# A change to a kernel

A Trainium2 kernel in Tile. Each change is traced through the code before it is run; then its result is given, and at the end why.

## The inputs

From the reference program:

~~~python
D_MODEL = 1024
BATCH = 1
SEQ = 1024
DEPTH = 1
DEC_BATCH = 1
DEC_SEQ = 1024
PAST_LEN = 128
HEAD_DIM = 64
N_HEADS = 8
N_KV = 2
GROUP = N_HEADS // N_KV
ATT_WIDTH = N_HEADS * HEAD_DIM
KV_WIDTH = N_KV * HEAD_DIM
GM_HEADS = 8
GM_HD = 64
GM_WIDTH = GM_HEADS * GM_HD
MIX_WIDTH = ATT_WIDTH + GM_WIDTH
IN_WIDTH = ATT_WIDTH + 2 * KV_WIDTH + 2 * GM_WIDTH
BLK = 128
WINDOW = 128
CHUNK = 128
N_BUCKETS = 32
MAX_DIST = 128
D_FF = int(math.ceil(8 * D_MODEL / 3 / 256) * 256)
EPS = 1e-6
NEG = -1e30
kernel_name = "hymba_style_window_gqa_gmlp_encoder"
_drawn_inputs = setup_inputs
def setup_inputs(seed: int = 0) -> dict:
    key = jax.random.key(seed)
    ks = jax.random.split(key, 20)
    f = jnp.float32
    nrm = lambda k, shape, s: jax.random.normal(k, shape, f) * s
    L = DEPTH
    return {
        "x_prompt": nrm(ks[0], (BATCH, SEQ, D_MODEL), 1.0),
        "x_sample": nrm(ks[1], (DEC_BATCH, DEC_SEQ, D_MODEL), 1.0),
        "rel_bias_table": nrm(ks[2], (N_BUCKETS, N_HEADS), 0.5),
        "norm1": 1.0 + nrm(ks[3], (L, D_MODEL), 0.05),
        "w_in": nrm(ks[4], (L, D_MODEL, IN_WIDTH), D_MODEL ** -0.5),
        "q_gain": 1.0 + nrm(ks[5], (L, HEAD_DIM), 0.05),
        "k_gain": 1.0 + nrm(ks[6], (L, HEAD_DIM), 0.05),
        "sink": nrm(ks[7], (L, N_HEADS), 0.5),
        "v_gain": 1.0 + nrm(ks[8], (L, GM_WIDTH), 0.05),
        "w_s": nrm(ks[9], (L, GM_HEADS, CHUNK, CHUNK), CHUNK ** -0.5),
        "b_s": 1.0 + nrm(ks[10], (L, GM_HEADS, CHUNK), 0.1),
        "attn_out_gain": 1.0 + nrm(ks[11], (L, ATT_WIDTH), 0.05),
        "gmlp_out_gain": 1.0 + nrm(ks[12], (L, GM_WIDTH), 0.05),
        "w_o": nrm(ks[13], (L, MIX_WIDTH, D_MODEL), MIX_WIDTH ** -0.5),
        "norm2": 1.0 + nrm(ks[14], (L, D_MODEL), 0.05),
        "w_gate": nrm(ks[15], (L, D_MODEL, D_FF), D_MODEL ** -0.5),
        "w_up": nrm(ks[16], (L, D_MODEL, D_FF), D_MODEL ** -0.5),
        "w_down": nrm(ks[17], (L, D_FF, D_MODEL), D_FF ** -0.5),
    }
def setup_inputs(seed=0):
    import zlib
    import numpy as np
    out = dict(_drawn_inputs(seed))
    spreads = {}
    factors = {'sink': 64.0, 'v_gain': 3.129, 'b_s': 3.565}
    for name, (base, spread) in spreads.items():
        noise = np.random.default_rng([zlib.crc32(name.encode()), seed]).standard_normal(out[name].shape)
        drawn = base * np.exp(spread * noise) if base else spread * noise
        out[name] = __import__('jax').numpy.asarray(drawn.astype(out[name].dtype))
    for name, factor in factors.items():
        out[name] = (out[name] * factor).astype(out[name].dtype)
    return out
~~~

## The kernel

This version passes the check below. Parts that the changes do not touch are left out, as marked.

~~~python
import math
from contextlib import ExitStack
import concourse.bass as bass
import concourse.tile as tile
from concourse import mybir
from concourse.masks import make_identity
from concourse._compat import with_exitstack
F32 = mybir.dt.float32
F32R = mybir.dt.float32r
F16 = mybir.dt.float16
AF = mybir.ActivationFunctionType
ALU = mybir.AluOpType
AX = mybir.AxisListType
P = 128
D = 1024
KD = D // P
NT = 16
TS = 8
NH = 8
NKV = 2
HD = 64
AW = 512
GW = 512
# ... lines 24 to 28 left out
GROUP = 4
# ... lines 30 to 44 left out
def plan_order(steps):
    seen = {}
    keys = []
    for n, (fn, _) in enumerate(steps):
        i = seen[fn.__name__] = seen.get(fn.__name__, -1) + 1
        keys.append((WHEN[fn.__name__][i] if WHEN else 0, n))
    return [n for _, n in sorted(keys)]
@with_exitstack
def kernel_body(
    ctx: ExitStack,
    tc: tile.TileContext,
    xn: bass.AP,
    xT: bass.AP,
    w_in: bass.AP,
    w_o: bass.AP,
    wg: bass.AP,
    wu: bass.AP,
    wd: bass.AP,
# ... lines 63 to 68 stand in the diff
):
    nc = tc.nc
    cp = ctx.enter_context(tc.tile_pool(name="cp", bufs=1))
    sm = ctx.enter_context(tc.tile_pool(name="sm", bufs=4))
    big = ctx.enter_context(tc.tile_pool(name="big", bufs=4))
    k4p = ctx.enter_context(tc.tile_pool(name="k4p", bufs=1))
# ... lines 75 to 81 stand in the diff
        return big.tile(list(shape), dt, tag="h16", name=name)
    def small(name, w, bufs=2, dt=F32):
        return sm.tile([P, w], dt, tag=f"s_{name}", name=name, bufs=bufs)
    def mm(name, shape):
        return psm.tile(list(shape), F32, tag="mm", name=name)
    def xx(name, shape):
        return psx.tile(list(shape), F32, tag="xx", name=name)
    def split_gain16(hi, lo, src, gain):
        nc.scalar.mul(hi, src, gain)
        nc.vector.scalar_tensor_tensor(lo, src, gain, hi, ALU.mult, ALU.subtract)
    load = nc.sync.dma_start
    store = nc.sync.dma_start
    ident = cp.tile([P, P], F32, name="ident")
    make_identity(nc, ident)
    nhalf = cp.tile([P, 16], F32, name="nhalf")
    nc.gpsimd.memset(nhalf, -0.5)
    pm = cp.tile([P, 2], F32, name="pm")
    nc.gpsimd.memset(pm[:, 0:1], -0.5)
    nc.gpsimd.memset(pm[:, 1:2], 0.5)
    onec = cp.tile([P, P], F32, name="onec")
    nc.gpsimd.memset(onec, 1.0)
    cst = cp.tile([P, 3 * KD + 2 * NH + 2], F32, name="cst")
    nc.sync.dma_start(cst, consts)
# ... lines 105 to 111 stand in the diff
    nc.vector.tensor_scalar(gsign, gprod, 0.0, -2.0, ALU.is_ge, ALU.mult)
    nc.vector.tensor_scalar_add(gsign, gsign, 1.0)
    nc.vector.tensor_mul(gprod, gprod, gsign)
    nc.vector.tensor_scalar_mul(gprod, gprod, -1.0 / math.sqrt(HD))
# ... lines 116 to 118 left out
    skc = cp.tile([P, NH], F32, name="skc")
    nc.vector.tensor_scalar(skc, sks, -1.0, SINK_CLAMP, ALU.mult, ALU.add)
    def rsqrt_mean(name, ms, w, eps, up=1.0):
        t = small(name + "_e", w)
        if up == 1.0:
            nc.vector.tensor_scalar_add(t, ms, eps)
        else:
            nc.vector.tensor_scalar(t, ms, eps, up**-2, ALU.add, ALU.mult)
        r = small(name + "_r", w)
        nc.gpsimd.tensor_tensor(r, t, nhalf[:, :w], ALU.pow)
        return r
    mix_a = [dr.tile([P, AW], F32, name=f"mix_a{t}") for t in range(NT)]
    xh_d = [dr.tile([P, 2, KD, P], F16, name=f"xh_d{t}") for t in range(NT)]
    gv_d = [dr.tile([P, GW], F32, name=f"gv_d{t}") for t in range(NT)]
# ... lines 133 to 139 stand in the diff
    rstd1 = [rstd_all[:, t : t + 1] for t in range(NT)]
    w_in_v = w_in.rearrange("(k p) c -> p k c", p=P)
    steps = []
    wq16 = h16("wq16", (P, 2, KD, 512), F16)
    misc = h16("misc", (P, 4096), F32)
    kv16 = misc[:, 0:2048].bitcast(F16).rearrange("p (z k c) -> p z k c", z=2, k=KD)
    ws16 = misc[:, 2048:3072].bitcast(F16).rearrange("p (z h c) -> p z h c", z=2, h=NH)
# ... lines 147 to 157 left out
    T = {}
# ... lines 159 to 161 left out
    def lazy(key, make):
        if key not in T:
            T[key] = make()
        return T[key]
    def tabs_rows():
        tabs = T["tabs"] = cp.tile([NKV * 16 + 1, NH], F32, name="tabs")
# ... lines 168 to 180 left out
    def warm_fill():
        T["warm"] = k4("S", "warm", (P, 512), F16)
        nc.vector.memset(T["warm"], 0.0)
    def warm_mm():
        ps = xx("ps_warm", [P, 512])
        for _ in range(8):
            nc.tensor.matmul(ps, T["warm"][:, 0:P], T["warm"], start=True, stop=True)
    def x0_load(k):
        xs = lazy(("xs0", k // 2), lambda: k4("XL", f"xs_s{k}", (P, 2, GROUP, P)))
        load(xs[:, k % 2], xT[0:GROUP, :, k, :].rearrange("t p j -> p t j"))
    def x0_hi(k):
        hi = lazy(("xh0", k // 2), lambda: k4("M", f"xh_s{k}", (P, 2, GROUP, P), F32R))
        nc.scalar.copy(hi[:, k % 2], T["xs0", k // 2][:, k % 2])
    def x0_lo(k):
        lo = lazy(("xl0", k // 2), lambda: k4("L", f"xl_s{k}", (P, 2, GROUP, P), F32R))
        hi = T["xh0", k // 2][:, k % 2]
        nc.vector.tensor_sub(lo[:, k % 2], T["xs0", k // 2][:, k % 2], hi.bitcast(F32))
    def wq_load(k):
        raw = lazy(("wqr", k // 2), lambda: k4("L", f"wqr{k}", (P, 2, AW)))
        load(raw[:, k % 2], w_in_v[:, k, 0:AW])
    def wq_raw(k):
        return T["wqr", k // 2][:, k % 2]
    def wq_hi(k):
        wt = T["wqt", k] = k4("S", f"wqt{k}", (P, 2, AW), F32R)
        nc.scalar.mul(wt[:, 0], wq_raw(k), g1s[:, k : k + 1])
# ... lines 206 to 301 left out
    def x16_mm(ps, x, w, ks):
        for k in ks:
            xh, xl = x[:, 0, k, :], x[:, 1, k, :]
# ... lines 305 to 349 left out
    def qkv_hi(k, kv):
        dst, src = (kv16, wkv_raw(k)) if kv else (wq16, wq_raw(k))
        nc.scalar.mul(dst[:, 0, k], src, g_of(S_QKV, k))
    def qkv_lo(k, kv):
        dst, src = (kv16, wkv_raw(k)) if kv else (wq16, wq_raw(k))
# ... lines 355 to 366 left out
    def g_load(z, n):
        src = w_in_v[:, 2 * n : 2 * n + 2, gc0[z] : gc0[z] + GW]
# ... lines 369 to 371 left out
        else:
            dst = g_block(z)[:, 2 * n + 2 : 2 * n + 4].rearrange("p k z c -> p k (z c)").bitcast(F32)
# ... lines 374 to 412 left out
    kT, vS, qT, live = {}, {}, {}, {}
# ... lines 414 to 422 left out
    def kv_mm(t, j):
# ... lines 424 to 429 left out
        for k in ks:
            xh, xl = x0(k, t)
# ... lines 432 to 437 left out
    def q_out(t):
        pq = pq0[t] if t < GROUP else T["pq", t]
        qk = qk_tile(t)
        dst = qk[:, 0:AW].rearrange("p (j v d) -> p v j d", v=NKV, d=HD)
        src = pq.rearrange("p (v j d) -> p v j d", v=NKV, d=HD)
# ... lines 443 to 469 left out
    def qk_sum(t):
        ss = T["ss", t] = small("qk_ss", 10)
# ... lines 472 to 483 left out
        nc.tensor.transpose(T["pk", t], T["qk", t][:, AW:640], ident)
# ... lines 485 to 487 left out
            nc.tensor.transpose(T["pt", t][:, j, :], T["qk", t][:, j * P : (j + 1) * P], ident)
# ... lines 489 to 497 left out
        nc.vector.scalar_tensor_tensor(k[:, 1, ks], T["pk", t], kg, k[:, 0, ks], ALU.mult, ALU.subtract)
# ... lines 499 to 506 left out
    def score_mm(t, hp):
        s = t // TS
        lo_b, nb, _ = band(t)
        W = nb * P
# ... lines 511 to 518 left out
    def score_out(t, hp, v):
        _, nb, off = band(t)
# ... lines 521 to 553 left out
    def p_hi(t, hp):
        W = band(t)[1] * P
        ph = T["ph", t, hp] = k4("M", f"ph{t}_{hp}", (P, 2, 2, W), F16)
        nc.scalar.copy(ph[:, 0], T["sc", t, hp][:, :, :W])
    def p_lo(t, hp):
        W = band(t)[1] * P
        ph = T["ph", t, hp]
        nc.vector.tensor_sub(ph[:, 1], T["sc", t, hp][:, :, :W], ph[:, 0])
    def p_turn(t, hp):
        W = band(t)[1] * P
        pT = T["pT", t, hp] = k4("L" if hp in (0, 3) else "M", f"pT{t}_{hp}", (P, 2, 2, W), F16)
        dst = pT.rearrange("p c j (b q) -> p (c j b) q", q=P)
        load(dst, T["ph", t, hp].rearrange("p c j w -> p (c j w)"), transpose=True)
    def pv_mm(t, hp, v):
        if ("po", t) not in T:
            T["po", t] = mm(f"po{t}", [P, NH, HD])
        lo_b, nb, _ = band(t)
# ... lines 571 to 689 left out
    def wo_gain_mm():
        T["psw"] = xx("ps_w", [P, KD])
        nc.tensor.matmul(T["psw"], onec, wss, start=True, stop=True)
    def wo_gain_add():
        tot = T["wtot"] = small("m", 1)
        nc.vector.tensor_reduce(tot, T["psw"], AX.X, ALU.add)
        nc.vector.tensor_scalar_add(tot, tot, 1e-37)
    def wo_gain_pow():
        r = T["wr"] = small("den", 1)
# ... lines 699 to 705 left out
    def wo_tiles(i):
        if i not in wo:
            wo[i] = [k4("M" if i < 4 else "L", f"wo{i}{c}", (P, 4, 512), F16) for c in "hl"]
        return wo[i]
    def wo_load(k, j):
        r = T["wraw", k, j] = k4("XN", f"wr{k + 4 * j}", (P, 2, 512))
        load(r, w_o[(k + 4 * j) * P : (k + 4 * j + 1) * P, :].rearrange("p (z d) -> p z d", z=2))
    def wo_mul(k, j):
        r = T["wraw", k, j]
        nc.scalar.mul(r, r, wgain[:, k + 4 * j : k + 4 * j + 1])
    def wo_block(k, i):
        return T["wraw", k, i // 2][:, i % 2]
    def wo_hi(k, i, b):
        nc.scalar.copy(wo_tiles(i)[0][:, k, :], wo_block(k, b))
# ... lines 720 to 722 left out
    def wo_sub(k, dst, a, b):
        nc.vector.tensor_sub(wo_block(k, dst), wo_block(k, a), wo_block(k, b))
    def wo6_load(z):
        st = T["wo6", z] = k4("XN", f"wq_{z}", (P, 2, 512))
        r0 = (4 + 2 * z) * P
        load(st, w_o[r0 : r0 + 2 * P, 512:D].rearrange("(k p) d -> p k d", p=P))
    def wo6_hi(k):
        nc.scalar.mul(wo_tiles(6)[0][:, k, :], T["wo6", k // 2][:, k % 2], wgain[:, 4 + k : 5 + k])
    def wo6_lo(k):
        w = wo_tiles(6)
        nc.vector.scalar_tensor_tensor(
            w[1][:, k, :], T["wo6", k // 2][:, k % 2], wgain[:, 4 + k : 5 + k], w[0][:, k, :], ALU.mult, ALU.subtract
        )
    EARLY = [(0, 0), (0, 1), (1, 0), (1, 1)]
    kss = cp.tile([P, 8], F32, name="kss")
    winvs, wsc = {}, {}
    n2r = cp.tile([P, 2], F32, name="n2_r")
    def norm_pair(name, total, mul, width=1):
        e = cp.tile([P, 2 * width], F32, name=name + "_e")
        r = cp.tile([P, 2 * width], F32, name=name + "_r")
        for j in range(2):
            nc.vector.tensor_scalar(e[:, j : j + 1], total, mul, 1e-37, ALU.mult, ALU.add)
        nc.gpsimd.tensor_tensor(r, e, pm, ALU.pow)
        return r
    def n2_sum():
        T["n2ss"] = small("m", 1)
        nc.scalar.activation(small("sums", KD), n2g, AF.Square, accum_out=T["n2ss"])
    def n2_mm():
        T["ps_n2"] = xx("ps_n2", [P, 1])
        nc.tensor.matmul(T["ps_n2"], onec, T["n2ss"], start=True, stop=True)
    def n2_add():
        e = T["n2e"] = small("den", 2)
        for j in range(2):
# ... lines 756 to 763 stand in the diff
        load(T["es", i], (wg, wu)[m][2 * p + i % 2].rearrange("p k c -> p (k c)"))
    def early_sum(i):
        nc.scalar.activation(T["es", i], T["es", i], AF.Square, accum_out=kss[:, i : i + 1])
    es_er = cp.tile([P, 2, 4], F32, name="es_er")
    for j, key in enumerate(EARLY):
        wsc[key], winvs[key] = es_er[:, 1, j : j + 1], es_er[:, 0, j : j + 1]
    def early_mm():
        T["ps_es"] = xx("ps_es", [P, 4, 2])
        nc.tensor.matmul(T["ps_es"], onec, kss, start=True, stop=True)
    def early_add():
        e = es_er[:, 0]
        nc.vector.tensor_reduce(e, T["ps_es"], AX.X, ALU.add)
        nc.vector.tensor_scalar(e, e, W_NORM**-2, 1e-37, ALU.mult, ALU.add)
    def early_pow():
        nc.gpsimd.tensor_tensor(es_er[:, 1], es_er[:, 0], nhalf[:, 0:4], ALU.pow)
    def early_out():
        e, r = es_er[:, 0], es_er[:, 1]
        nc.vector.tensor_mul(e, e, r)
        nc.vector.tensor_scalar_mul(e, e, n2r[:, 1:2])
    pairs = [(s * TS + q, s * TS + q + 4) for s in range(2) for q in range(4)]
    def mix_load(n, j, z):
        t = pairs[n][j]
        if ("mix", t) not in T:
            T["mix", t] = k4("XL", f"mix{t}")
        load(T["mix", t][:, z * 512 : (z + 1) * 512], (mix_a, mix_g)[z][t])
    def res_load(n, j):
        t = pairs[n][j]
        T["xr", t] = k4("XN", f"xr{t}")
        load(T["xr", t], xn[t])
    def mix_turn(n, j, z):
        t = pairs[n][j]
        pt = T["pm", n, 2 * j + z] = xx(f"pm{t}_{z}", [P, 4, P])
        for c in range(4):
            k = z * 4 + c
            nc.tensor.transpose(pt[:, c, :], T["mix", t][:, k * P : (k + 1) * P], ident)
    def o_sc(n):
        if ("osc", n) not in T:
            T["osc", n] = h16(f"sc{n}", (P, 8, 4, P), F32)
        return T["osc", n]
    def o_ops(n, i):
        if ("omo", n, i // 2) not in T:
            T["omo", n, i // 2] = k4("S", f"mo{n}_{i // 2}", (P, 2, 2, 4, P), F16)
        tl = T["omo", n, i // 2][:, i % 2]
        return tl[:, 0], tl[:, 1]
# ... lines 808 to 811 left out
    def mo_hi(n, i):
        nc.scalar.copy(o_ops(n, i)[0], o_src(n, i))
    def mo_lo(n, i):
        hi, lo = o_ops(n, i)
        nc.vector.tensor_sub(lo, o_src(n, i), hi)
    def mo_copy(n):
        nc.scalar.copy(o_sc(n)[:, 0], T["pm", n, 2])
    def mo_comb(n, c):
# ... lines 820 to 822 left out
        elif c == 2:
            nc.vector.tensor_sub(s2, s1, T["pm", n, 0])
        elif c == 3:
# ... lines 826 to 828 left out
    def o_product(n, i, part):
        bank = "abacdcd"[i]
        if i in (0, 1, 3, 4) and part == 0:
            T["w", n, bank] = mm(f"w{bank}{n}", [P, 512])
        ps, first, last = T["w", n, bank], i in (0, 1, 3, 4), True
        hi, lo = o_ops(n, i)
        for k in (2 * part, 2 * part + 1):
            wh, wl = wo[i][0][:, k, :], wo[i][1][:, k, :]
            more = dict(skip_group_check=not first)
            nc.tensor.matmul(ps, hi[:, k, :], wh, start=first and k == 0, stop=False, **more)
            nc.tensor.matmul(ps, hi[:, k, :], wl, start=False, stop=False, **more)
            nc.tensor.matmul(ps, lo[:, k, :], wh, start=False, stop=last and k == 3, **more)
    def o_flat(n, i):
        return o_sc(n)[:, i].rearrange("p a b -> p (a b)")
    def o_u2(n):
        nc.scalar.copy(o_flat(n, 5), T["w", n, "a"])
    def o_p7(n):
        nc.scalar.copy(o_flat(n, 6), T["w", n, "c"])
    def o_p5(n):
        nc.scalar.copy(o_flat(n, 7), T["w", n, "d"])
    def o_comb(n, c):
# ... lines 850 to 852 left out
        elif c == 1:
            nc.vector.tensor_add(p7, p7, u2)
        elif c == 2:
            nc.vector.tensor_add(o_flat(n, 0), T["w", n, "c"], u2)
        elif c == 3:
            nc.vector.tensor_add(p7, p7, p5)
        else:
            nc.vector.tensor_add(u2, T["w", n, "d"], u2)
    def o_done(n, j, z):
        x = T["xr", pairs[n][j]]
# ... lines 863 to 868 stand in the diff
        xs = T["x1", t] = k4("L", f"xs{t}")
        ms = T["ms1", t] = small("x_ms", 1)
        nc.scalar.activation(xs, T["xr", t], AF.Square, scale=1.0 / 32.0, accum_out=ms)
    def x1_eps(t):
# ... lines 873 to 959 stand in the diff
        p = visits[v][0]
        w = (wg, wu)[m]
        raws[key] = []
        for c in range(2):
            r = k4(tag or ("XL", "XN")[m], f"raw{v}_{m}_{c}", (P, KD, P))
            load(r, w[2 * p + c])
            raws[key].append(r)
    junk_e = []
    def square_sum(src, acc):
        if not junk_e:
            junk_e.append(k4("XN", "junk_e"))
        nc.scalar.activation(junk_e[0], src, AF.Square, accum_out=acc)
    def key_sum(key):
        ss = small("mx", 2)
        for c in range(2):
            square_sum(raws[key][c].rearrange("p k c -> p (k c)"), ss[:, c : c + 1])
        wsc[key] = ss
    def key_scale(key):
        p, m = key
        ss = wsc[key]
        ps = xx(f"pks{p}_{m}", [P, 2])
        nc.tensor.matmul(ps, onec, ss, start=True, stop=True)
        tot = small("m", 1)
        nc.vector.tensor_reduce(tot, ps, AX.X, ALU.add)
        e = small("den", 2)
        for j in range(2):
            nc.vector.tensor_scalar(e[:, j : j + 1], tot, W_NORM**-2, 1e-37, ALU.mult, ALU.add)
        r = small(("f", "sums")[m], 2)
        nc.gpsimd.tensor_tensor(r, e, pm, ALU.pow)
        iv = small(("rs", "v_ms")[m], 1)
        nc.vector.tensor_mul(iv, r[:, 1:2], n2r[:, 1:2])
        wsc[key], winvs[key] = r[:, 0:1], iv
    def raw_blocks(key):
        r0, r1 = raws[key]
        return r0[:, 0:4, :], r0[:, 4:8, :], r1[:, 0:4, :], r1[:, 4:8, :]
    def prep_comb(key, i, z):
        nm = "_".join(map(str, key))
        a11, a12, a21, a22 = raw_blocks(key)
        if (key, i // 2) not in ssum:
            ssum[key, i // 2] = k4("S", f"{('ss', 'st')[i // 2]}{nm}", (P, 2, 4, P))
        dst = ssum[key, i // 2]
        if i == 1 and z == 0:
            nc.vector.tensor_add(dst[:, 0], a21, a22)
        elif i == 1:
            nc.vector.tensor_sub(dst[:, 1], dst[:, 0], a11)
        elif z == 0:
            nc.vector.tensor_sub(dst[:, 0], a11, a21)
        else:
            nc.vector.tensor_sub(dst[:, 1], a12, ssum[key, 0][:, 1])
    def prep_src(key, i):
        a11, a12, _, a22 = raw_blocks(key)
# ... lines 1011 to 1013 left out
    def prep_hi(key, i):
        nm = "_".join(map(str, key))
        if (key, "t", i // 2) not in wops:
            wops[key, "t", i // 2] = k4("M", f"op{nm}_{i}", (P, 2, 2, 4, P), F16)
        op = wops[key, i] = wops[key, "t", i // 2][:, i % 2]
        nc.scalar.mul(op[:, 0], prep_src(key, i), wsc[key])
    def prep_lo(key, i):
        op = wops[key, i]
        nc.vector.scalar_tensor_tensor(op[:, 1], prep_src(key, i), wsc[key], op[:, 0], ALU.mult, ALU.subtract)
    def prep_op(key, i):
        if i in (1, 3):
            prep_comb(key, i, 0)
            prep_comb(key, i, 1)
        prep_hi(key, i)
        prep_lo(key, i)
    def product(key, s, i, ps, first, last):
        op = wops[key, i]
        th, tl = tops[s, i]
        for k in range(4):
            more = dict(skip_group_check=not first)
            nc.tensor.matmul(ps, op[:, 0, k, :], th[:, k, :], start=first and k == 0, stop=False, **more)
            nc.tensor.matmul(ps, op[:, 0, k, :], tl[:, k, :], start=False, stop=False, **more)
# ... lines 1036 to 1038 left out
    def last_step(i):
        for fn in last.get(i, ()):
            fn()
    asum = [cp.tile([P, 2 * NP], F32, name=f"asum{s}") for s in range(2)]
    wdss = cp.tile([P, NF], F32, name="wdss")
    def wd_sum(c):
# ... lines 1045 to 1072 stand in the diff
        key = (v, m)
        nm = f"{v}_{m}_{s}"
        bank = (mm, xx)[m]
        iv = winvs[key]
        if m == 0:
            gates[s, p] = [k4("S", f"g{s}_{p}_{c}", (P, 2, 512)) for c in range(2)]
        g0, g1 = gates[s, p]
        ua = k4("S", f"ua{nm}", (P, 2, 512))
        ub = k4("S", f"ub{nm}", (P, 2, 512))
        u2, p7, p5 = ua[:, 0], ub[:, 0], ub[:, 1]
        nxt = (v + 1, 0)
# ... lines 1084 to 1133 stand in the diff
            nc.vector.scalar_tensor_tensor(g, src, iv, g, ALU.mult, ALU.mult)
        out_ = gate if m == 0 else up
        pa = bank(f"pa{nm}", [P, 512])
        product(key, s, 0, pa, True, True)
        nc.scalar.copy(u2, pa)
# ... lines 1139 to 1148 left out
        nc.scalar.copy(p7, pc)
# ... lines 1150 to 1152 left out
        nc.scalar.copy(p5, pd)
# ... lines 1154 to 1166 left out
        if m == 1:
            del gates[s, p]
            for c, g in ((1, g1), (0, g0)):
                col = slice(2 * p + c, 2 * p + c + 1)
                square_sum(g.rearrange("p a b -> p (a b)"), asum[s][:, col])
            sa = k4("S", f"sa{s}_{p}", (P, 2, 512))
            sb = k4("S", f"sb{s}_{p}", (P, 2, 512))
# ... lines 1174 to 1178 left out
            for i, a in enumerate(acts):
                store(act_d[i][:, p, s, :], a)
    def add(fn, *args):
        steps.append((fn, args))
    def scale(j):
        for fn in (scale_mm, scale_add, scale_pow, scale_out):
            add(fn, j)
    def x_norm(t):
        for fn in (xn_load, xn_sum, xn_eps, xn_pow):
# ... lines 1188 to 1193 left out
        for fn in (x_hi, x_lo, x_turn, x_store):
# ... lines 1195 to 1199 left out
        for fn in (k_out, v_hi, v_lo, qk_sq, qk_sum, qk_pow, qk_scale, k_turn, q_turn, k_hi, k_lo, q_hi, q_lo):
            add(fn, t)
    def attention(t):
        for hp in range(4):
# ... lines 1204 to 1211 left out
        for fn in (sink_arg, sink_exp, inv_sum):
            add(fn, t)
        for hp in range(4):
            for v in range(NKV):
                add(pv_mm, t, hp, v)
        for fn in (o_out, o_sq, o_eps, o_pow, o_scale, o_store):
# ... lines 1218 to 1244 left out
        for fn in (x0_hi, x0_lo, wq_hi, wq_lo):
            add(fn, k)
        for part in range(3):
# ... lines 1248 to 1297 left out
    for fn in (ws_hi, ws_lo, vg_sum, vg_add, vg_pow, vg_out):
# ... lines 1299 to 1308 left out
    def wo_prep(k):
# ... lines 1310 to 1315 left out
        for dst, a, b in ((0, 1, 0), (1, 3, 1), (3, 3, 0), (2, 2, 3)):
            add(wo_sub, k, dst, a, b)
# ... lines 1318 to 1321 left out
        for fn in (gm_load, gm_y, gm_sq, gm_eps, gm_pow, gm_norm, gm_hi, gm_lo, gm_mm, gm_s):
# ... lines 1323 to 1327 left out
        for fn in (gu_out, gu_mul, gu_sq, gu_eps, gu_pow, gu_scale, gu_store):
# ... lines 1329 to 1336 left out
        if n in (6, 8, 10, 12):
            wo_prep((n - 6) // 2)
    for z in range(2):
        add(wo6_load, z)
# ... lines 1341 to 1347 stand in the diff
            for z in range(2):
                add(mix_load, n, j, z)
                add(mix_turn, n, j, z)
        for j in range(2):
            add(res_load, n, j)
        add(mo_copy, n)
        for i, c in ((0, None), (2, None), (5, 1), (3, 3), (4, None), (1, 2), (6, 4)):
            if c is not None:
                add(mo_comb, n, c)
# ... lines 1357 to 1382 stand in the diff
            for part in range(2):
                add(o_product, n, i, part)
            if i == 0:
                add(o_u2, n)
            elif i == 1:
                add(o_comb, n, 0)
            elif i == 2:
                add(o_done, n, 0, 0)
            elif i == 3:
                add(o_p7, n)
            elif i == 4:
                add(o_p5, n)
                add(o_comb, n, 1)
            elif i == 5:
# ... lines 1397 to 1401 left out
            else:
                add(o_comb, n, 4)
                add(o_done, n, 0, 1)
                x1_norm(t)
# ... lines 1406 to 1414 stand in the diff
    for fn in (early_mm, early_add, early_pow, early_out):
        add(fn)
    add(load_raw, (0, 0), "S")
    add(load_raw, (0, 1))
    for i in range(7):
        if i in (1, 3):
            add(prep_comb, (0, 0), i, 0)
            add(prep_comb, (0, 0), i, 1)
        add(prep_hi, (0, 0), i)
# ... lines 1424 to 1431 stand in the diff
    def all_sum(name, cols, mul):
        w = cols.shape[1]
        ps = xx(f"ps{name}", [P, w])
        nc.tensor.matmul(ps, onec, cols, start=True, stop=True)
        tot = cp.tile([P, 1], F32, name=name + "_t")
        nc.vector.tensor_reduce(tot, ps, AX.X, ALU.add)
        return norm_pair(name, tot, mul)
    wds = []
    blocks = [p for p, ss in visits if 1 in ss]
    def load_wd(p):
        if p < 4:
            if p % 2 == 0:
                wds.append(h16(f"wd{p}", (P, 2, 2, 2, 512), F32))
# ... lines 1445 to 1447 left out
        else:
            parts = [k4("L" if p < 10 else "M", f"wd{p}_{j}", (P, 2, 512)) for j in range(2)]
        for j in range(2):
            c = 2 * blocks[p] + j
            load(parts[j], wd[c * P : (c + 1) * P, :].rearrange("p (z d) -> p z d", z=2))
# ... lines 1453 to 1456 left out
    def act_scale(s):
        asc[s] = all_sum(f"asr{s}", asum[s], A_NORM**-2)
        dinv[s] = cp.tile([P, 1], F32, name=f"dinv{s}")
        nc.vector.tensor_mul(dinv[s], asc[s][:, 1:2], wdr[0][:, 1:2])
    def down_prep(i, p, late=None):
        st = k4("XL", f"as{i}_{p}", (P, 2, 512))
        load(st, act_d[i][:, blocks[p]])
        if i == 0:
            load_wd(p)
        x1, x2 = wblk[p][0][:, 0], wblk[p][0][:, 1]
        x3, x4 = wblk[p][1][:, 0], wblk[p][1][:, 1]
        a = k4("S", f"a{i}_{p}", (P, 2, 2, 512), F16)
        w = {0: x1, 2: x3, 3: x2, 5: x3, 4: x1, 6: x4}.get(i)
        if i == 1:
            wt = k4("M", f"wt{p}", (P, 512))
            w = wt
            nc.vector.tensor_sub(x1, x2, x1)
            nc.vector.tensor_sub(w, x4, x1)
            nc.vector.tensor_sub(x3, x3, w)
        elif i == 3:
            nc.vector.tensor_sub(w, x4, x2)
        wop = k4("M", f"wop{i}_{p}", (P, 2, 512), F16)
# ... lines 1479 to 1481 left out
        if late is None:
# ... lines 1483 to 1488 left out
    def down_mm(banks, group, first, last, more, which=(0, 1)):
        for b in range(8):
# ... lines 1491 to 1493 left out
            cs = slice(q * P, (q + 1) * P)
# ... lines 1495 to 1515 left out
    def y_load(i):
# ... lines 1517 to 1519 left out
        else:
            pairs = [k4("XN" if c < 3 else "S", f"y{i}_{c}", (P, 2, 512)) for c in range(4)]
# ... lines 1522 to 1533 left out
    for fn in late:
# ... lines 1535 to 1540 left out
    for n, (i, p) in enumerate(steps):
# ... lines 1542 to 1547 left out
        if p == 0 and not more:
            banks = [(mm, xx)[b // 4](f"pd{i}_{b}", [P, 512]) for b in range(8)]
        if n == len(steps) - 2:
            held = ops
        else:
            group = [held, ops] if n == len(steps) - 1 else [ops]
            down_mm(banks, group, p == 0 and not more, p == NP - 1, more)
        if i in corner and p == 2:
            ys = y_load(i)
        if i in (4, 5, 6) and p == 6:
            for b in range(8):
                src = (vb if i == 4 else ub)[:, b]
                nc.vector.scalar_tensor_tensor(ys[b], src, dinv[b // 4], ys[b], ALU.mult, ALU.add)
        if p < NP - 1:
            continue
        if i == 3:
            vb = h16("vb", (P, 8, 512), F32)
        for b in range(8):
            u, ps = ub[:, b], banks[b]
            if i == 0:
                nc.scalar.copy(u, ps)
            elif i == 1:
                nc.vector.tensor_add(u, ps, u)
            elif i == 3:
                nc.vector.tensor_add(vb[:, b], ps, u)
            else:
                t, sl = rows_of(b, i)
                nc.vector.scalar_tensor_tensor(ys[b], ps, dinv[b // 4], ys[b], ALU.mult, ALU.add)
                store(out[t][:, sl], ys[b])
_OUT_SHAPE = (NT, P, D)
# ... lines 1578 to 1593 left out
def _layout(inputs):
    import numpy as np
    a = {k: np.asarray(v) for k, v in inputs.items()}
    x = np.concatenate([a["x_prompt"], a["x_sample"]], axis=1).reshape(NT, P, D)
    xT = x.reshape(NT, P, KD, P).transpose(0, 3, 2, 1)
    def cols(w):
        return w[0].reshape(KD, P, NF, P).transpose(2, 1, 0, 3)
    def per_part(v):
        return v.reshape(-1, P).T
    both = [np.concatenate([a[k]] * 2, axis=1).reshape(P, 1) for k in ("q_gain", "k_gain")]
    sink = np.broadcast_to(a["sink"].reshape(1, NH), (P, NH))
    gains = np.concatenate([a["attn_out_gain"], a["gmlp_out_gain"]], axis=1)
    consts = [per_part(a["norm1"]), per_part(gains), per_part(a["norm2"]), sink, a["b_s"][0].T, *both]
    consts = np.concatenate(consts, axis=1)
    arrays = [
# ... lines 1609 to 1612 left out
        ("wg", cols(a["w_gate"])),
        ("wu", cols(a["w_up"])),
        ("wd", a["w_down"][0]),
# ... lines 1616 to 1621 stand in the diff
    return [(n, np.ascontiguousarray(v)) for n, v in arrays]
def kernel(**inputs):
    import concourse.bacc as _bacc
# ... lines 1625 to 1631 stand in the diff
        args.append(
            nc.dram_tensor(f"in_{name}_dram", a.shape, _mybir.dt.from_np(a.dtype), kind="ExternalInput").ap()
        )
# ... lines 1635 to 1638 left out
    y = r.results[0]["out_0_dram"].reshape(2, 1, TS * P, D)
    return y[0], y[1]
~~~

## The check

Each version is built for the chip and then run in the instruction-level simulator with its race detector on. The run must end, and the outputs must be finite and agree with the reference within bounds. A version can fail by a data race, a semaphore race, a deadlock, NaN or inf, wrong values, a read of memory that it has not written, or a refusal by the build. The simulator fills memory that was never written with NaN and refuses most reads of bytes that still belong to an earlier tile. Tile gives a tile its slot at its first write; tiles of one tag take their slots in the order in which the code first writes them, while other ready work may be reordered; a deadlock over slots is found when the kernel is built.

## Change 1, to the kernel above

~~~diff
--- before.py
+++ after.py
@@ -63,6 +63,7 @@
     wsT: bass.AP,
     consts: bass.AP,
     vg: bass.AP,
+    n2: bass.AP,
     tab: bass.AP,
     onehot: bass.AP,
     out: bass.AP,
@@ -75,7 +76,7 @@
     psm = ctx.enter_context(tc.tile_pool(name="psm", bufs=4, space=bass.MemoryType.PSUM))
     psx = ctx.enter_context(tc.tile_pool(name="psx", bufs=4, space=bass.MemoryType.PSUM))
     dr = ctx.enter_context(tc.tile_pool(name="dr", bufs=1, space=bass.MemoryType.DRAM))
-    slots = {"L": 12, "M": 8, "XL": 3, "XN": 3, "S": 9}
+    slots = {"L": 12, "M": 8, "XL": 4, "XN": 4, "S": 11}
     def k4(tag, name, shape=(P, D), dt=F32):
         return k4p.tile(list(shape), dt, tag=tag, name=name, bufs=slots[tag])
     def h16(name, shape=(P, KD, 512), dt=F32R):
@@ -105,7 +106,6 @@
     g1s, gos, n2g = (cst[:, n * KD : (n + 1) * KD] for n in range(3))
     sks, bss = (cst[:, 3 * KD + n * NH : 3 * KD + (n + 1) * NH] for n in range(2))
     qgs, kgs = (cst[:, 3 * KD + 2 * NH + n : 3 * KD + 2 * NH + n + 1] for n in range(2))
-    n2s = cp.tile([P, KD], F32, name="n2s")
     gains = cp.tile([P, 4], F32, name="gains")
     qg, kg, gprod, gsign = (gains[:, n : n + 1] for n in range(4))
     nc.vector.tensor_mul(gprod, qgs, kgs)
@@ -133,7 +133,7 @@
     gu_d = {t: dr.tile([P, GW], F32, name=f"gu_d{t}") for t in AHEAD}
     mix_g = [dr.tile([P, GW], F32, name=f"mix_g{t}") for t in range(NT)]
     x1_d = [dr.tile([P, D], F32, name=f"x1_d{t}") for t in range(NT)]
-    t_d = [[dr.tile([P, 4, 512], F32, name=f"t_d{s}_{i}") for i in range(7)] for s in range(2)]
+    nat_d = [[dr.tile([512, 2 - j // 3, 2, 512], F16, name=f"nat_d{s}_{j}") for j in range(4)] for s in range(1)]
     act_d = [dr.tile([P, NF // 2, 2, 512], F32, name=f"act_d{i}") for i in range(7)]
     row_d = dr.tile([NH, 512], F32, name="row_d")
     rstd_all = cp.tile([P, NT], F32, name="rstd_all")
@@ -756,8 +756,11 @@
             nc.vector.tensor_scalar(e[:, j : j + 1], T["ps_n2"], H_NORM**-2, 1e-37, ALU.mult, ALU.add)
     def n2_pow():
         nc.gpsimd.tensor_tensor(n2r, T["n2e"], pm, ALU.pow)
+    def n2_load():
+        T["n2row"] = k4("XL", "n2row")
+        nc.sync.dma_start(T["n2row"], n2.to_broadcast([P, D]))
     def n2_out():
-        nc.vector.tensor_scalar_mul(n2s, n2g, n2r[:, 0:1])
+        nc.vector.tensor_scalar_mul(T["n2row"], T["n2row"], n2r[:, 0:1])
     def early_load(i):
         p, m = EARLY[i // 2]
         T["es", i] = k4("XL", f"es{i}")
@@ -863,6 +866,7 @@
         src = {(0, 0): T["w", n, "a"], (1, 0): o_flat(n, 0), (1, 1): o_flat(n, 6), (0, 1): o_flat(n, 5)}[j, z]
         sl = slice(z * 512, (z + 1) * 512)
         nc.vector.scalar_tensor_tensor(x[:, sl], src, winv, x[:, sl], ALU.mult, ALU.add)
+    r1s = cp.tile([P, TS], F32, name="r1s")
     def x1_store(t):
         store(x1_d[t], T["xr", t])
     def x1_sq(t):
@@ -873,87 +877,104 @@
         e = T["e1", t] = small("x_e", 1)
         nc.vector.tensor_scalar_add(e, T["ms1", t], EPS)
     def x1_pow(t):
-        r = T["r1", t] = small("a_r", 1)
+        r = T["r1", t] = r1s[:, t - TS : t - TS + 1] if t >= TS else small("a_r", 1)
         nc.gpsimd.tensor_tensor(r, T["e1", t], nhalf[:, :1], ALU.pow)
     def x1_scale(t):
-        nc.scalar.mul(T["x1", t], T["xr", t], T["r1", t])
-    B11, T2, B21, T3, T1, T4, B22 = range(7)
-    def h2_turn(t, z):
-        pt = T["ph2", t, z] = xx(f"ph{t}_{z}", [P, 4, P])
-        for j in range(4):
-            k = z * 4 + j
-            nc.tensor.transpose(pt[:, j, :], T["x1", t][:, k * P : (k + 1) * P], ident)
-    def h2_out(t, z):
-        if ("hf", t) not in T:
-            T["hf", t] = k4("L", f"hf{t}", (P, KD, P))
-        for j in range(4):
-            k = z * 4 + j
-            nc.scalar.mul(T["hf", t][:, k, :], T["ph2", t, z][:, j, :], n2s[:, k : k + 1])
+        nc.vector.scalar_tensor_tensor(T["x1", t], T["xr", t], T["r1", t], T["n2row"], ALU.mult, ALU.mult)
     def h2_cs(t):
         s, i = divmod(t, TS)
         q = i % 4
         return s, slice(q * P, (q + 1) * P)
-    def h2_store(t, z):
+    def h2_block(t, i):
+        if i in (0, 2):
+            return T["x1", t][:, 256 * i : 256 * i + 512]
+        if i == 6:
+            return T["x1", t + 4][:, 512:D]
+        return T["hc", t, int(i == 3 or i == 5)][:, int(i in (1, 5))]
+    def h2_comb(t, c):
+        b11, b21 = (T["x1", t][:, 512 * z : 512 * z + 512] for z in range(2))
+        b12, b22 = (T["x1", t + 4][:, 512 * z : 512 * z + 512] for z in range(2))
+        dst = lazy(("hc", t, c // 2), lambda: k4("L", f"hc{t}_{c // 2}", (P, 2, 512)))[:, c % 2]
+        if c == 0:
+            nc.vector.tensor_sub(dst, b12, b11)
+        elif c == 1:
+            nc.vector.tensor_sub(dst, b22, T["hc", t, 0][:, 0])
+        elif c == 2:
+            nc.vector.tensor_sub(dst, b22, b12)
+        else:
+            nc.vector.tensor_sub(dst, b21, T["hc", t, 0][:, 1])
+    def h2_pack(t, j):
+        return lazy(("hp", t, j), lambda: k4("S", f"hp{t}_{j}", (P, 2, 2, 512), F16))
+    def h2_hi(t, i):
+        nc.scalar.copy(h2_pack(t, i // 2)[:, i % 2, 0], h2_block(t, i))
+    def h2_lo(t, i):
+        pk = h2_pack(t, i // 2)[:, i % 2]
+        nc.vector.tensor_sub(pk[:, 1], h2_block(t, i), pk[:, 0])
+    def h2_store(t, j):
         s, cs = h2_cs(t)
-        if t % TS < 4:
-            op = (B11, B21)[z]
-        else:
-            op = B22
-        store(t_d[s][op][:, :, cs], T["hf", t][:, 4 * z : 4 * z + 4, :])
-    def h2_comb(t, c):
-        def b(j, z):
-            return T["hf", t - 4 + 4 * j][:, 4 * z : 4 * z + 4, :]
-        dst = lazy(("ta", t, c // 2), lambda: k4("L", f"t{'ab'[c // 2]}{t}", (P, 2, 4, P)))[:, c % 2]
-        if c == 0:
-            nc.vector.tensor_sub(dst, b(1, 0), b(0, 0))
-        elif c == 1:
-            nc.vector.tensor_sub(dst, b(1, 1), T["ta", t, 0][:, 0])
-        elif c == 2:
-            nc.vector.tensor_sub(dst, b(1, 1), b(1, 0))
-        else:
-            nc.vector.tensor_sub(dst, b(0, 1), T["ta", t, 0][:, 1])
-    def h2_cstore(t, c):
-        s, cs = h2_cs(t)
-        store(t_d[s][(T1, T2, T3, T4)[c]][:, :, cs], T["ta", t, c // 2][:, c % 2])
-    tops = {}
-    top16 = {}
-    traw = {}
-    def top_load(s, i, z, tag="XL"):
-        traw[s, i, z] = k4(tag, f"tr{s}_{i}_{z}", (P, 2, 512))
-        load(traw[s, i, z], t_d[s][i][:, 2 * z : 2 * z + 2, :])
+        n = 1 if j == 3 else 2
+        store(nat_d[s][j][cs, 0:n], h2_pack(t, j)[:, 0:n])
+    tops, top16 = {}, {}
     def top_pair(s, i):
         if (s, i) not in tops:
             if i < 4:
-                if (s, i // 2) not in top16:
-                    top16[s, i // 2] = h16(f"top{s}_{i}", (P, 2, 2, 4, 512), F16)
-                tl = top16[s, i // 2][:, i % 2]
+                tl = lazy(("top16", s, i // 2), lambda: h16(f"top{s}_{i}", (P, 2, 2, 4, 512), F16))[:, i % 2]
                 tops[s, i] = (tl[:, 0], tl[:, 1])
             else:
                 tops[s, i] = tuple(k4("L", f"top{s}_{i}{c}", (P, 4, 512), F16) for c in "hl")
         return tops[s, i]
-    def top_hi(s, i, z):
-        nc.scalar.copy(top_pair(s, i)[0][:, 2 * z : 2 * z + 2, :], traw[s, i, z])
-    def top_lo(s, i, z):
-        hi, lo = top_pair(s, i)
-        zs = slice(2 * z, 2 * z + 2)
-        nc.vector.tensor_sub(lo[:, zs, :], traw[s, i, z], hi[:, zs, :])
-    def top_src(t, i):
-        if i in (0, 2):
-            return T["hf", t][:, 2 * i : 2 * i + 4, :]
-        return T["ta", t + 4, int(i == 3)][:, int(i == 1)]
-    def part_hi(t, i):
+    def h2_turn(t, j):
         s, cs = h2_cs(t)
-        nc.scalar.copy(top_pair(s, i)[0][:, :, cs], top_src(t, i))
-    def part_lo(t, i):
+        top_pair(s, 2 * j)
+        top_pair(s, 2 * j + 1)
+        dst = T["top16", s, j].rearrange("p i z k c -> p (i z k) c")[:, :, cs]
+        load(dst, h2_pack(t, j).rearrange("p i z d -> p (i z d)"), transpose=True)
+    def top_turn(s, i, z):
+        load(top_pair(s, i)[z], nat_d[s][i // 2][:, i % 2, z], transpose=True)
+    LATE = (0, 2, 6, 4, 3, 1, 5)
+    def late_load(t):
+        for u in (t, t + 4):
+            T["x1", u] = k4("XL" if u == t else "XN", f"xl{u}")
+            load(T["x1", u], x1_d[u])
+    def late_block(t, i):
+        u, z = {0: (t, 0), 4: (t, 0), 2: (t, 1), 5: (t, 1), 3: (t + 4, 0), 6: (t + 4, 1), 1: (t + 4, 1)}[i]
+        return T["x1", u][:, 512 * z : 512 * z + 512]
+    def late_split(t, i):
+        n = LATE.index(i)
+        pk = lazy(("lp", t, n // 2), lambda: k4("S", f"lp{t}_{n // 2}", (P, 2, 2, 512), F16))[:, n % 2]
+        src = late_block(t, i)
+        nc.scalar.copy(pk[:, 0], src)
+        nc.vector.tensor_sub(pk[:, 1], src, pk[:, 0])
         s, cs = h2_cs(t)
-        hi, lo = top_pair(s, i)
-        nc.vector.tensor_sub(lo[:, :, cs], top_src(t, i), hi[:, :, cs])
-    def top_conv(s, i, z):
-        top_hi(s, i, z)
-        top_lo(s, i, z)
+        pair = top_pair(s, i)
+        if i < 4:
+            dst = T["top16", s, i // 2][:, i % 2].rearrange("p z k c -> p (z k) c")[:, :, cs]
+            load(dst, pk.rearrange("p z d -> p (z d)"), transpose=True)
+        else:
+            for z in range(2):
+                load(pair[z][:, :, cs], pk[:, z], transpose=True)
+    def late_comb(t, i):
+        a, b = {4: (3, 0), 3: (6, 3), 1: (6, 4), 5: (2, 1)}[i]
+        nc.vector.tensor_sub(late_block(t, i), late_block(t, a), late_block(t, b))
+    def late_steps():
+        for t in range(TS, TS + 4):
+            yield lambda: late_load(t)
+            for u in (t, t + 4):
+                yield lambda: x1_scale(u)
+            for i in (0, 2, 6):
+                yield lambda: late_split(t, i)
+            def both():
+                late_comb(t, 4)
+                late_comb(t, 3)
+            yield both
+            for i in (4, 3):
+                yield lambda: late_split(t, i)
+            for i in (1, 5):
+                yield lambda: late_comb(t, i)
+                yield lambda: late_split(t, i)
     raws, wops, ssum = {}, {}, {}
     NP = NF // 2
-    visits = [(0, (0,))] + [(p, (0, 1)) for p in range(1, NP)] + [(0, (1,))]
+    visits = [(p, (0,)) for p in range(3)] + [(p, (0, 1)) for p in range(3, NP)] + [(p, (1,)) for p in range(3)]
     mats = [(v, m, s) for v, (p, ss) in enumerate(visits) for s in ss for m in range(2)]
     def load_raw(key, tag=None):
         v, m = key
@@ -1045,28 +1066,12 @@
         st = k4("XL", f"wds{c}")
         load(st, wd[c * P : (c + 1) * P, :])
         nc.scalar.activation(st, st, AF.Square, accum_out=wdss[:, c : c + 1])
-    tq = [(i, z) for i in range(7) for z in range(2)]
-    tn = [0]
-    def top_step():
-        k = tn[0]
-        tn[0] += 1
-        if k % 2 == 0:
-            if k >= 4:
-                top_conv(1, *tq[k // 2 - 2])
-            top_load(1, *tq[k // 2])
-        elif k == 2 * len(tq) - 1:
-            top_conv(1, *tq[-2])
-            top_conv(1, *tq[-1])
+    second = late_steps()
     wd_next = iter(range(NF))
     def wd_step():
         c = next(wd_next, None)
         if c is not None:
             wd_sum(c)
-    def soon(key, i):
-        if i == 0:
-            load_raw(key, "XN")
-        for j in {2: (0, 1), 3: (2, 3), 4: (4,), 5: (5,), 6: (6,)}.get(i, ()):
-            prep_op(key, j)
     def matrix(n):
         v, m, s = mats[n]
         p, ss = visits[v]
@@ -1084,50 +1089,41 @@
         live = v + 1 < len(visits)
         def prep(i):
             first, final = s == ss[0], s == ss[-1]
-            if v == 0:
-                if m == 0:
-                    prep_op((0, 1), i)
-                else:
-                    soon((1, 0), i)
-                top_step()
-                return
-            if v == 1 and first:
-                if m == 0:
-                    soon((1, 1), i)
-                top_step()
-                if m == 0:
-                    return
-            elif m == 0 and first:
-                prep_op((v, 1), i)
-                if live and i == 0:
-                    load_raw(nxt)
+            for step in second:
+                step()
+                break
             if n == len(mats) - 1:
                 last_step(i)
+            if m == 0 and first:
+                prep_op((v, 1), i)
             if not live:
                 return
+            if m == 1 and final:
+                prep_op(nxt, i)
+            if len(ss) == 1:
+                key = (v + 1, m)
+                if i == 0:
+                    load_raw(key)
+                if i == 3 and key not in EARLY:
+                    key_sum(key)
+                if i == 5 and key not in EARLY:
+                    key_scale(key)
+                return
+            if m == 0 and first and i == 0:
+                load_raw(nxt)
             if m == 1 and first:
-                if v == 1:
-                    if i == 3:
-                        load_raw(nxt)
-                elif i == 1:
+                if i == 1:
                     key_sum(nxt)
-                if v > 1 and i in ((3, 5, 6) if v < 6 else (3, 5)):
+                if i in ((3, 5, 6) if v < 9 else (3, 5)):
                     wd_step()
             if m == 0 and final:
                 if i == 0:
-                    if v == 1:
-                        key_sum(nxt)
-                    else:
-                        key_scale(nxt)
+                    key_scale(nxt)
                     load_raw((v + 1, 1))
-                if i == 2 and v == 1:
-                    key_scale(nxt)
                 if i == 4:
                     key_sum((v + 1, 1))
-            if m == 1 and final:
-                prep_op(nxt, i)
-                if i == 5:
-                    key_scale((v + 1, 1))
+            if m == 1 and final and i == 5:
+                key_scale((v + 1, 1))
         def gate(dst, src):
             nc.scalar.activation(dst, src, AF.Silu, scale=iv)
         def up(g, src):
@@ -1341,7 +1337,7 @@
         for k in (2 * z, 2 * z + 1):
             add(wo6_hi, k)
             add(wo6_lo, k)
-    for fn in (n2_sum, n2_mm, n2_add, n2_pow, n2_out):
+    for fn in (n2_load, n2_sum, n2_mm, n2_add, n2_pow, n2_out):
         add(fn)
     def mix_prep(n):
         for j in range(2):
@@ -1357,26 +1353,18 @@
             add(mo_hi, n, i)
             add(mo_lo, n, i)
     def x1_norm(t):
-        for fn in (x1_store, x1_sq, x1_eps, x1_pow, x1_scale):
+        for fn in (x1_store, x1_sq, x1_eps, x1_pow):
             add(fn, t)
-    def part(t, i):
-        add(part_hi, t, i)
-        add(part_lo, t, i)
+        if t < TS:
+            add(x1_scale, t)
     def h2(t):
-        for z in range(2):
-            add(h2_turn, t, z)
-            add(h2_out, t, z)
-            if t < 4:
-                part(t, 2 * z)
-            elif t % TS < 4 or z == 1:
-                add(h2_store, t, z)
-        if t % TS >= 4:
-            for c in range(4):
+        for c, i in ((None, 0), (None, 2), (0, 4), (1, 1), (2, 3), (3, 5), (None, 6)):
+            if c is not None:
                 add(h2_comb, t, c)
-                if t < TS and c in (1, 2):
-                    part(t - 4, 2 * c - 1)
-                else:
-                    add(h2_cstore, t, c)
+            add(h2_hi, t, i)
+            add(h2_lo, t, i)
+        for j in range(4):
+            add(h2_turn if t < 4 and j < 2 else h2_store, t, j)
     def pair(n):
         t, u = pairs[n]
         for i in range(7):
@@ -1406,9 +1394,8 @@
     for n in range(len(pairs)):
         mix_prep(n)
         pair(n)
-        for t in pairs[n]:
-            h2(t)
         if n < 4:
+            h2(pairs[n][0])
             for i in (2 * n, 2 * n + 1):
                 add(early_load, i)
                 add(early_sum, i)
@@ -1424,8 +1411,7 @@
         add(prep_lo, (0, 0), i)
     for i in (4, 5, 6):
         for z in range(2):
-            for fn in (top_load, top_hi, top_lo):
-                add(fn, 0, i, z)
+            add(top_turn, 0, i, z)
     for n in plan_order(steps):
         fn, args = steps[n]
         fn(*args)
@@ -1616,6 +1602,7 @@
         ("wsT", a["w_s"][0].transpose(2, 0, 1)),
         ("consts", consts),
         ("vg", a["v_gain"].reshape(1, GW)),
+        ("n2", a["norm2"].reshape(1, D)),
         ("tab", a["rel_bias_table"]),
         ("onehot", _bucket_onehot()),
     ]
@@ -1625,7 +1612,7 @@
     import concourse.tile as _tile
     from concourse import mybir as _mybir
     from concourse.bass_utils import run_bass_kernel_spmd as _run
-    nc = _bacc.Bacc("TRN2", target_bir_lowering=False, num_devices=1)
+    nc = _bacc.Bacc("TRN2", target_bir_lowering=False, num_devices=1, dynamic_dma_scratch_size=256)
     arrays, args = {}, []
     for name, a in _layout(inputs):
         arrays[f"in_{name}_dram"] = a
~~~

### Trace

1. The diff in order.
- Signature: new `n2` input.
- `slots`: XL 3 to 4, XN 3 to 4, S 9 to 11.
- `n2s` is removed; `t_d` becomes `nat_d` (DRAM, F16, s=0 only).
- `n2_load`/`n2_out`: a row tile `n2row` in XL, scaled in place.
- `r1s` is a new constant tile `[P, 8]`; `x1_pow` writes a column of it for t >= 8.
- `x1_scale` becomes a vector op of `T["xr", t]`, `r1` and `n2row`.
- The h2 block: combinations in row layout (L), fp16 packs (S), DMA transposes into `top16`, or stores to `nat_d`.
- `late_*`: rows 8 to 15 are reloaded from `x1_d` and processed inside `matrix`.
- `visits`, `prep`: p = 0..2 are split by s; loads, sums and scales are moved.
- Step list: `n2_load` first; `x1_scale` and h2 only for t < 8; `top_turn` for i = 4, 5, 6.
- Host: `n2` array; `dynamic_dma_scratch_size=256`.

2. The slot growth is 1 + 1 + 2 = 4 tiles of 4096 bytes, 16 KiB per partition. The smaller DMA scratch gives back close to 16 KiB if the default is the 16 KiB carveout that the Trainium skill's SBUF page gives. `n2s` goes and `r1s` comes, 32 bytes each in payload. Pool lines are left out, so the total cannot be formed.

3. Is `n2row` written before use? `n2_load` DMAs `n2.to_broadcast([P, D])`, a `[1, 1024]` array with a repeating source, which is allowed for a DMA source. `n2_out` multiplies by `n2r[:, 0:1]`, written by `n2_pow` before it in the list. Then `x1_scale` reads it. Its last reader is the late `x1_scale(15)`, so one XL slot stays taken until then.

4. Early h2, pair t = 0, u = 4. `x1_sq` makes `T["x1", t]` in L; `x1_scale` writes it whole. Combination c=0 gives b12-b11 in hc0[0] (i=4, `int(i in (1, 5))` = 0); c=1 gives b22-hc0[0] in hc0[1] (i=1); c=2 gives b22-b12 in hc1[0] (i=3); c=3 gives b21-hc0[1] in hc1[1] (i=5). `h2_block` selects these same halves, and i=6 takes `x1[t+4][:, 512:]`. Indices agree.

5. Transposes: `h2_turn` loads from `[P, 2048]` F16 on the sync queue, where the Trainium skill's DMA page requires HWDGE, a 2-byte dtype and an SBUF destination. `top_turn` reads `nat_d[0][2 or 3][:, i % 2, z]`, which is `[512, 512]`. For j = 3 the tensor has one plane and i = 6 uses index 0. All transposes shown use `nc.sync`, so one stream. This closes.

6. Does the generator capture its loop variables too late? `for step in second: step(); break` calls each lambda while `late_steps` is suspended at its yield, so `t` and `u` still hold that trip's values. `break` does not close the generator because `second` holds it. Steps per t: 1 + 2 + 3 + 1 + 2 + 4 = 13, so 52 in all. Matrices before the first s=1 product: visits 0, 1, 2 with two each, and visit 3 s=0 with two, 8 × 7 = 56 calls if `prep` is called for each of the seven products; most of those calls are left out. 52 fits.

7. The late data. `late_load(t)` does `T["x1", u] = k4("XL" if u == t else "XN", f"xl{u}")` and `load(T["x1", u], x1_d[u])`. Then `x1_scale(u)` runs `scalar_tensor_tensor(T["x1", t], T["xr", t], T["r1", t], T["n2row"], ...)`. Which tile is `T["xr", u]` here? The only printed assignment is in `res_load`: `T["xr", t] = k4("XN", f"xr{t}")`. `late_load` does not rebind it. So the reloaded bytes are overwritten unread, and the late scale reads the original residual tile from the pair phase.

8. What does that do to XN? A tile's release depends on all its accessors, so `xr8` ... `xr15` stay live until their late `x1_scale`. For u = 8..15 nothing scales earlier, as `if t < TS: add(x1_scale, t)` is false. XN has 4 slots. Could an early slot be handed over in time? `xr8` is released by `x1_scale(8)`, which writes `xl8` in XL; even granting that this runs ahead, and the same for 9, 10 and 11, four tiles remain: `xr12`, `xr13`, `xr14`, `xr15`.

9. These four are released by `x1_scale(12)` to `x1_scale(15)`. Each writes `xl12` to `xl15`, and for u = t + 4 the tag is XN. First writes in XN follow code order: the `xr` tiles, then the raw pair of `load_raw, (0, 1)` (default tag XN for m=1), then `xl12`. So the raw pair and `xl12` need XN slots while `xr12`..`xr15` hold all 4. `xr12` leaves only after `x1_scale(12)`, which needs `xl12` to have its slot; `xr13` leaves after `xl13`, which is behind `xl12`; likewise 14 and 15. Each wait points to a later member of the same tag: a cycle that no reordering of ready work opens. In fact XN stalls sooner, since `xr9` also waits on `xl9`, behind `xl8` and the `(1, 0)` raws in XL.

10. Could the read instead land on another tile's bytes? That would need the slot to be passed on with a reader outstanding; the release covers the late reader, so the slot is held instead.

11. Remaining places. `late_comb`: 4 = b12-b11 into b11's place after split 0, 3 = b22-b12 into b12's, 1 = b22-T into b22's after split 6, 5 = b21-(1) into b21's after split 2; the values match step 4. `key_sum`/`key_scale` for single visits skip the EARLY keys (0,·), (1,·), whose scales come from `early_out`; key (2,·) is summed at i = 3 and scaled at i = 5, before its `prep_op` in the next visit.

12. Weighing: the slot cycle in step 9 rests on printed lines and holds on every schedule, and it is found at build time before any value is computed. The open space total of step 2 is the only earlier risk, and the scratch cut roughly balances it. The forecast is that scheduling should stop with XN tiles waiting on each other.

Verdict before the run: it deadlocks (chance of passing: 4 in 100).

### Result

The version deadlocked.

~~~text
DeadlockException: Deadlock detected!
Tile xr14_7457 (needed by I-7458, InstDMACopy from kernel.py::795) is waiting for a slot of tag 'XN' of pool 'k4p' (bufs=4); all of that tag's slots are held by xr10_7455, xr12_7121, xr13_7289, xr9_7287.
Tile xl9_8119 (needed by I-8120, InstDMACopy from kernel.py::938) is waiting for a slot of tag 'XL' of pool 'k4p' (bufs=4); all of that tag's slots are held by n2row_6255, raw1_0_0_7841, raw1_0_1_7843, xl8_7834.
If the tiles on a line above must be live at the same time, raise bufs= for their tag or give some of them another tag.
  line 1623, in kernel: with _tile.TileContext(nc) as tc:
~~~

## Trying a fix

Steps 7 to 9 found it: `xr9`, `xr10`, `xr12`, `xr13` hold all 4 XN slots while `xr14` waits. The XL line shows `xl9` behind `xl8`, `n2row` and two `raw1_0` tiles. The late `x1_scale` must read the reloaded tile, so `late_load` has to rebind `T["xr", u]`.

~~~diff
--- before.py
+++ after.py
@@ -935,5 +935,5 @@
     def late_load(t):
         for u in (t, t + 4):
-            T["x1", u] = k4("XL" if u == t else "XN", f"xl{u}")
+            T["x1", u] = T["xr", u] = k4("XL" if u == t else "XN", f"xl{u}")
             load(T["x1", u], x1_d[u])
     def late_block(t, i):
~~~

Each old `xr` tile now ends with its store and square in the pair phase, and `x1_scale` scales the reloaded tile in place, element by element. XL then needs `n2row`, one `xl` and two raws: 4. XN needs one `xl`, two raws and `junk_e`: 4. L is exactly full with 12 late operand tiles. These totals fit, but S and the left-out lines could still hide a fault, as could values the deadlock kept from being computed. Chance of passing: 83 in 100.

The patched version passed the check.

The run confirms that the rebinding ends the slot cycle and that the values agree; the patched version was not run on a chip. It cures the fault and gives up no part of the change. "has to rebind" is too strong: a separate late scale reading `T["x1", u]` would also serve. "12 late operand tiles" is false: six are the s = 0 operands that `top_turn` fills.

## Why change 1 failed

Two rules decide: first writes of one tag keep code order, as the check states, and a slot is held until all accessors of its tile are done, as step 8 says. Before the change `x1_scale` followed `x1_pow` in the pair phase for every t, so no `xr` tile waited for one that the matrices load later.

On a chip. The build stops while the instructions are being ordered, so no program exists and nothing reaches a chip.

The trace in hindsight. The forecast was right. Steps 7 to 9 decided it.

Step 9: "while `xr12`..`xr15` hold all 4" belongs to the case that step 8 grants and is not the state reached; `xr14` never got its slot. Step 9's own addition, that XN "stalls sooner" through `xl9`, is what the message shows: `xl9` waits in XL, where `xl8` is held until `late_comb` has read `xl12`, and `xl12` comes after `xr14` in XN. The cycle reached thus runs over two tags.

Step 11: EARLY keys "whose scales come from `early_out`" is false for `wsc`, which is `es_er[:, 1]` from `early_pow`; `early_out` finishes only `winvs`. Its "in the next visit" holds only for key (2, 1): `prep_op(nxt, i)` prepares key (2, 0) in visit 1 itself, in the m = 1 matrix, which is still after its scale.

Step 2 left the space total open and step 6 rested on `prep` calls that are all left out, not "most" of them; the patched version, with the same slots and step count, passed, so the space fits and the late steps come in time.

To carry over. When a change moves a tile's consumer to a later phase and reloads the data from DRAM, check that the consumer reads the reloaded tile; a leftover read of the original keeps its slot, and can close a cycle if the reload needs, directly or through other tiles that it waits for, a slot of that tag.
